# Transformer block with dilated and differential attention and gated feed-forward network

A Trainium2 kernel in Tile, and a series of changes to it. Each change is traced through the code, then its result is given.

The kernel normalises eight token tiles, transposes them, projects queries, keys and values, runs four differential heads and four pairs of dilated heads, and then applies the output projection, a gated feed-forward layer and a final norm. Each fp32 operand of a projection or feed-forward matmul is split into a high and a low `F32R` part, and three partial products accumulate in a PSUM bank; for most pairs the feed-forward layer combines seven block products where a plain scheme would use eight. Attention outputs, bias tables and feed-forward activations pass through DRAM tiles such as `mix_d`, `gtab` and `act_d`. SBUF and PSUM tiles rotate through tagged slots, for example four `mix` slots, eight `x1t` slots and three `S` banks. The scheduler records which instruction writes and reads each tile and generates every semaphore wait, and it assigns slots when the `TileContext` is left.

## The inputs

The reference program's inputs, by name, type and shape:

~~~text
x: float32 [1, 1024, 1024]
g_attn: float32 [1, 1024]
w_in: float32 [1, 1024, 3072]
w_out: float32 [1, 1024, 1024]
rel_bias: float32 [32, 12]
lambda_qk: float32 [1, 4, 64]
subln_g: float32 [1, 128]
g_ffn: float32 [1, 1024]
w_gate_up: float32 [1, 1024, 5632]
w_down: float32 [1, 2816, 1024]
g_final: float32 [1024]
~~~

## The kernel

This version passes the check below.

~~~python
import math
from contextlib import ExitStack
import numpy as np
import concourse.bacc as _bacc
import concourse.bass as bass
import concourse.tile as tile
from concourse import mybir
from concourse._compat import with_exitstack
from concourse.bass_utils import run_bass_kernel_spmd as _run
F32 = mybir.dt.float32
F32R = mybir.dt.float32r
AF = mybir.ActivationFunctionType
ALU = mybir.AluOpType
PSUM = bass.MemoryType.PSUM
DRAM = bass.MemoryType.DRAM
P = 128
S = 1024
D = 1024
KT = D // P
HD = 64
N_DIL = 8
N_DIFF = 4
N_HEADS = N_DIL + N_DIFF
D_FF = 2816
NFF = D_FF // P
N_BUCKETS = 32
MAX_DISTANCE = 2048
DILATIONS = ((128, 1), (512, 4), (2048, 16))
GLEN = 1152
NEG = -1e30
EPS = 1e-6
SUBLN_EPS = 1e-5
FILL = (26.5, 30.6, 20.6, 35.3, 25.7, 29.2)
R2 = 2.0
LAG = 4
T_LAG = 4
POOL_POWER = "f"
TB = 6
SHARED = "f0f2f4f6"
TOKENS = (0, 2, 4, 6, 1, 3, 5, 7)
BANKS = dict(S=3, T=2, O=1, P=2)
LAM_INIT = 0.8 - 0.6 * math.exp(0.0)
def bias_maps():
    dist = np.arange(GLEN) - (P - 1)
    n = np.maximum(dist, 0)
    half = N_BUCKETS // 2
    nf = np.maximum(n, 1).astype(np.float32)
    large = half + (
        np.log(nf / np.float32(half)) / np.float32(math.log(MAX_DISTANCE / half)) * np.float32(half)
    ).astype(np.int32)
    bucket = np.where(n < half, n, np.minimum(large, N_BUCKETS - 1))
    hot = (np.arange(N_BUCKETS)[:, None] == bucket[None]).astype(np.float32)
    count = np.zeros(GLEN, np.int64)
    for window, dil in DILATIONS:
        count += (dist >= 0) & (dist <= window) & (dist % dil == 0)
    rows = []
    for times, heads in ((count, N_DIL), ((dist >= 0).astype(np.int64), N_DIFF)):
        row = np.where(times > 0, np.log(np.maximum(times, 1)), NEG).astype(np.float32)
        rows += [row] * heads
    return np.concatenate([hot, np.stack(rows)]).astype(np.float32)
@with_exitstack
def tile_hybrid_block(
    ctx: ExitStack,
    tc: tile.TileContext,
    x: bass.AP,
    g_attn: bass.AP,
    w_in: bass.AP,
    w_out: bass.AP,
    rel_bias: bass.AP,
    lambda_qk: bass.AP,
    subln_g: bass.AP,
    g_ffn: bass.AP,
    w_gate_up: bass.AP,
    w_down: bass.AP,
    g_final: bass.AP,
    maps: bass.AP,
    eye: bass.AP,
    out: bass.AP,
):
    nc = tc.nc
    mm = nc.tensor.matmul
    cp = ctx.enter_context(tc.tile_pool(name="const", bufs=1))
    wp = ctx.enter_context(tc.tile_pool(name="weights", bufs=2))
    ep = ctx.enter_context(tc.tile_pool(name="end", bufs=1, side="right"))
    ep.tile([P, 56], F32, name="end_pad")
    dp = ctx.enter_context(tc.tile_pool(name="scratch", bufs=1, space=DRAM))
    pp = ctx.enter_context(tc.tile_pool(name="psum", bufs=2, space=PSUM))
    nc.scalar.preload_act_table_set("natural_log_exp_and_others")
    def psum(tag, name):
        return pp.tile([P, 512], F32, tag=tag, bufs=BANKS[tag], name=name)
    def vec(ap, n):
        return ap.partition_broadcast(P) if ap.shape == [n] else ap
    cp.tile([P, 32], F32, name="const_pad")
    ident = cp.tile([P, P], F32, name="ident")
    ones = cp.tile([P, P], F32R, name="ones")
    nhalf = cp.tile([P, 1], F32, name="nhalf")
    nc.vector.memset(nhalf, -0.5)
    sub_eps = cp.tile([P, 1], F32, name="sub_eps")
    nc.vector.memset(sub_eps, SUBLN_EPS)
    gsub = cp.tile([P, 1], F32, name="gsub")
    nlam = cp.tile([P, 1], F32, name="nlam")
    cp.tile([P, 32], F32, name="const_end")
    def broadcast(ap1d, n):
        return bass.AP(tensor=ap1d.tensor, offset=ap1d.offset, ap=[[0, P], [1, n]])
    def split_weights(src, a, name, tag="w", eng=None, parts=None):
        small = tag == "w"
        pool = wp if small else mapp
        raw = pool.tile([P, 1024], F32, tag="raw" if small else "KL", bufs=1 if small else 2, name=f"raw_{name}")
        nc.sync.dma_start(raw.rearrange("p (a b) -> p a b", a=a), src)
        if parts:
            w = parts
        elif small:
            w = [pool.tile([P, 1024], F32R, tag=tag, bufs=4, name=f"w_{name}_{i}") for i in "hl"]
        else:
            both = pool.tile([P, 2, 1024], F32R, tag=tag, name=f"w_{name}")
            w = [both[:, i, :] for i in range(2)]
        nc.scalar.copy(w[0], raw)
        (eng or nc.gpsimd).tensor_tensor(w[1], raw, w[0].bitcast(F32), op=ALU.subtract)
        return [w_.rearrange("p (a b) -> p a b", a=a) for w_ in w]
    def rms_power(st, eps, pool=False):
        m, r = st[:, 0:1], st[:, 1:2]
        nc.vector.tensor_scalar(m, m, 1.0 / D, eps, op0=ALU.mult, op1=ALU.add)
        if pool:
            nc.gpsimd.tensor_tensor(r, m, nhalf, op=ALU.pow)
            return
        u = st[:, 2:3]
        nc.scalar.activation(r, m, AF.Ln)
        nc.scalar.activation(r, r, AF.Exp, scale=-0.5)
        nc.vector.scalar_tensor_tensor(u, r, m, r, op0=ALU.mult, op1=ALU.mult)
        nc.vector.tensor_scalar(u, u, -0.5, 1.5, op0=ALU.mult, op1=ALU.add)
        nc.vector.tensor_tensor(r, r, u, op=ALU.mult)
    def norm(pool, src, g_b, t, name, hn=None):
        st = pool.tile([P, 3], F32, tag="nst", name=f"nst_{name}{t}")
        if hn is None:
            hn = pool.tile([P, D], F32, tag="hn", bufs=3 if name == "a" else LAG, name=f"hn_{name}{t}")
        nc.scalar.activation(hn, src, AF.Square, accum_out=st[:, 0:1])
        rms_power(st, EPS, name in POOL_POWER)
        for half in range(2):
            cols = slice(half * 512, (half + 1) * 512)
            if half and f"{name}{t}" in SHARED:
                nc.scalar.mul(hn[:, cols], src[:, cols], st[:, 1:2])
                nc.gpsimd.tensor_tensor(hn[:, cols], hn[:, cols], g_b[:, cols], op=ALU.mult)
                continue
            nc.vector.scalar_tensor_tensor(
                hn[:, cols], src[:, cols], st[:, 1:2], g_b[:, cols], op0=ALU.mult, op1=ALU.mult
            )
        return hn
    def transpose_in(hn, th, tl, t, name):
        for half in range(2):
            ps = psum("T", f"tp_{name}{t}_{half}")
            for i in range(4):
                k = 4 * half + i
                nc.tensor.transpose(ps[:, i * P : (i + 1) * P], hn[:, k * P : (k + 1) * P], ident)
            pv = ps.rearrange("p (a b) -> p a b", a=4)
            dst = (slice(None), slice(4 * half, 4 * half + 4), slice(t * P, (t + 1) * P))
            nc.scalar.copy(th[dst], pv)
            nc.vector.tensor_tensor(tl[dst], pv, th[dst].bitcast(F32), op=ALU.subtract)
    mapp_cm = tc.tile_pool(name="maps", bufs=2)
    mapp = mapp_cm.__enter__()
    vp_cm = tc.tile_pool(name="values", bufs=4)
    vp = vp_cm.__enter__()
    hp_cm = tc.tile_pool(name="hT", bufs=1, side="right")
    hp = hp_cm.__enter__()
    hTh = hp.tile([P, KT, S], F32R, name="hTh")
    hTl = hp.tile([P, KT, S], F32R, name="hTl")
    mix_d = {
        (w, k, c): dp.tile([2, P, 512], F32, name=f"mix{w}_d{k}_{c}")
        for w in "hl" for k in range(0, KT, 2) for c in range(2)
    }
    gtab = dp.tile([N_HEADS, GLEN], F32, name="gtab")
    w_in_v = w_in[0].rearrange("(k p) n -> p k n", p=P)
    HALF = N_DIL * HD
    QA, KA, VA, QB, KB, VB = (i * HALF for i in range(6))
    def project_v(col0, dil, name, res, ws=None):
        first = ws is not None
        ws = ws or [
            split_weights(w_in_v[:, 4 * i : 4 * i + 4, col0 : col0 + 256], 4, f"v{name}{i}")
            for i in range(2)
        ]
        vts = [vp.tile([P, KT, 2, P], F32R, tag="V", name=f"V{name}_{i}") for i in range(2)]
        for t in range(KT):
            ps = psum("P", f"vps{name}_{t}")
            sl = slice(t * P, (t + 1) * P)
            terms = [
                (l_[:, k, sl], ws[k // 4][w][:, k % 4, :])
                for k in range(KT)
                for l_, w in ((hTh, 0), (hTh, 1), (hTl, 0))
            ]
            if first and t == 0:
                terms = terms[0::3] + terms[2::3] + terms[1::3]
            for n, (l_, r_) in enumerate(terms):
                mm(ps[:, :256], l_, r_, start=n == 0, stop=n == 3 * KT - 1)
            for i in range(2):
                src = ps[:, i * P : (i + 1) * P]
                if not dil:
                    nc.scalar.copy(vts[i][:, t, 0, :], src)
                    nc.vector.tensor_tensor(
                        vts[i][:, t, 1, :], src, vts[i][:, t, 0, :].bitcast(F32), op=ALU.subtract
                    )
                else:
                    for e in range(2):
                        h_ = vts[i][:, t, e, e * HD : (e + 1) * HD]
                        l_ = vts[i][:, t, e, (1 - e) * HD : (2 - e) * HD]
                        s_ = src[:, e * HD : (e + 1) * HD]
                        nc.scalar.copy(h_, s_)
                        nc.vector.tensor_tensor(l_, s_, h_.bitcast(F32), op=ALU.subtract)
            yield 2.6
        res.extend(vts)
    def project_t(col0, name):
        wh, wl = split_weights(w_in_v[:, :, col0 : col0 + P], KT, name)
        for n in range(2):
            ps = psum("P", f"pps{name}_{n}")
            sl = slice(n * 512, (n + 1) * 512)
            i = 0
            for k in range(KT):
                for l_, r_ in ((wh, hTh), (wh, hTl), (wl, hTh)):
                    mm(ps, l_[:, k, :], r_[:, k, sl], start=i == 0, stop=i == 3 * KT - 1)
                    i += 1
            yield sl, ps
    def project_qk(qcol, kcol, name, res):
        qs = mapp.tile([P, 2, S], F32R, tag="QS", name=f"QS{name}")
        kh = mapp.tile([P, 2, S], F32R, tag="KH", name=f"KH{name}")
        kl = mapp.tile([P, 2, S], F32R, tag="KL", name=f"KL{name}")
        for sl, ps in project_t(qcol, f"q{name}"):
            for m in range(2):
                own, other = slice(m * HD, (m + 1) * HD), slice((1 - m) * HD, (2 - m) * HD)
                nc.scalar.mul(qs[own, m, sl], ps[own, :], HD**-0.5)
                nc.vector.scalar_tensor_tensor(
                    qs[other, m, sl],
                    ps[own, :],
                    HD**-0.5,
                    qs[own, m, sl].bitcast(F32),
                    op0=ALU.mult,
                    op1=ALU.subtract,
                )
            yield 5.2
        for sl, ps in project_t(kcol, f"k{name}"):
            for m in range(2):
                own, other = slice(m * HD, (m + 1) * HD), slice((1 - m) * HD, (2 - m) * HD)
                nc.scalar.copy(kh[own, m, sl], ps[own, :])
                nc.vector.tensor_tensor(
                    kl[own, m, sl], ps[own, :], kh[own, m, sl].bitcast(F32), op=ALU.subtract
                )
                for part in (kh, kl):
                    nc.sync.dma_start(part[other, m, sl].bitcast(F32), part[own, m, sl].bitcast(F32))
            yield 5.2
        res.extend((qs, kh, kl))
    def run_all(gen):
        for _ in gen:
            pass
    def mixed(main, fill, ratio):
        due = 0.0
        for cost in main:
            due += cost * ratio
            while due > 0:
                c = next(fill, None)
                if c is None:
                    break
                due -= c
    def mixed_part(main, fill, ratio):
        due = 0.0
        for cost in main:
            due += cost * ratio
            while due > 0:
                c = next(fill, None)
                if c is None:
                    return
                due -= c
        run_all(fill)
    def chain(*gens):
        for g in gens:
            yield from g
    start_cm = tc.tile_pool(name="start", bufs=2)
    sp = start_cm.__enter__()
    xts = {}
    def load_x(t):
        xts[t] = sp.tile([P, D], F32, tag="xt", bufs=3, name=f"xt_{t}")
        nc.sync.dma_start(xts[t], x[0, t * P : (t + 1) * P, :])
    rb = sp.tile([N_BUCKETS, N_HEADS], F32, tag="rb", bufs=1, name="rb")
    load_x(0)
    hot = sp.tile([N_BUCKETS, GLEN], F32, tag="hot", bufs=1, name="hot")
    nc.sync.dma_start(hot, maps[:N_BUCKETS, :])
    nc.sync.dma_start(rb, rel_bias)
    mask = sp.tile([N_HEADS, GLEN], F32, tag="mask", bufs=1, name="mask")
    ga = sp.tile([P, D], F32, tag="ga", bufs=1, name="ga")
    nc.sync.dma_start(ga, broadcast(g_attn[0], D))
    nc.sync.dma_start(mask, maps[N_BUCKETS:, :])
    nc.sync.dma_start(ident, eye)
    ones_f = sp.tile([P, P], F32, tag="ones_f", bufs=1, name="ones_f")
    nc.vector.memset(ones_f, 1.0)
    nc.vector.tensor_copy(ones, ones_f)
    vd = []
    wv = [
        split_weights(
            w_in_v[:, 4 * i : 4 * i + 4, VB : VB + 256], 4, f"vd0{i}", ("QS", "KH")[i], nc.vector if i else None
        )
        for i in range(2)
    ]
    gt = sp.tile([N_HEADS, GLEN], F32, tag="gt", bufs=1, name="gt")
    for c in range(3):
        ps = psum("S", f"gps_{c}")
        cols = slice(c * 384, (c + 1) * 384)
        mm(ps[:N_HEADS, :384], rb, hot[:, cols], start=True, stop=True)
        nc.vector.tensor_tensor(gt[:, cols], ps[:N_HEADS, :384], mask[:, cols], op=ALU.add)
    nc.sync.dma_start(gtab, gt)
    gen_vd = project_v(VB, False, "d0", vd, wv)
    for t in range(KT):
        if t == 0:
            load_x(1)
        if t + 2 < KT:
            load_x(t + 2)
        transpose_in(norm(sp, xts[t], ga, t, "a"), hTh, hTl, t, "a")
        if t > 0:
            next(gen_vd)
    run_all(gen_vd)
    lq = sp.tile([P, 4 * HD], F32, tag="lq", bufs=1, name="lq")
    nc.sync.dma_start(lq, broadcast(lambda_qk[0, 0], 4 * HD))
    nc.sync.dma_start(gsub, subln_g[0].rearrange("(p o) -> p o", o=1))
    nc.vector.tensor_scalar(gsub, gsub, 1.0 - LAM_INIT, None, op0=ALU.mult)
    lst = sp.tile([P, 2], F32, tag="lst", bufs=1, name="lst")
    for i in range(2):
        lo = sp.tile([P, HD], F32, tag="lo", name=f"lo_{i}")
        nc.vector.tensor_tensor_reduce(
            out=lo,
            in0=lq[:, 2 * i * HD : (2 * i + 1) * HD],
            in1=lq[:, (2 * i + 1) * HD : (2 * i + 2) * HD],
            scale=1.0,
            scalar=0.0,
            op0=ALU.mult,
            op1=ALU.add,
            accum_out=lst[:, i : i + 1],
        )
    nc.scalar.activation(lst, lst, AF.Exp)
    nc.vector.tensor_tensor(nlam, lst[:, 1:2], lst[:, 0:1], op=ALU.subtract)
    nc.vector.tensor_scalar(nlam, nlam, -LAM_INIT, None, op0=ALU.add)
    start_cm.__exit__(None, None, None)
    at_cm = tc.tile_pool(name="attn", bufs=2)
    ap_ = at_cm.__enter__()
    def chunks(qb):
        nk = qb + 1
        if nk <= 4:
            return [(0, nk)]
        first = (nk + 1) // 2
        return [(0, first), (first, nk)]
    def load_strip(head):
        strip = ap_.tile([P, S], F32, tag="strip", name=f"strip_{head}")
        nc.sync.dma_start(
            strip, bass.AP(tensor=gtab.tensor, offset=gtab.offset + head * GLEN, ap=[[1, P], [1, S]])
        )
        return strip
    def softmax_parts(qk, m, qb, strip, name):
        qs, kh, kl = qk
        st = ap_.tile([P, 8], F32, tag="st", bufs=8, name=f"st_{name}")
        qsl = slice(qb * P, (qb + 1) * P)
        parts = []
        cs = chunks(qb)
        for c, (a, b) in enumerate(cs):
            n = (b - a) * P
            ks = slice(a * P, b * P)
            ps = psum("S", f"s_{name}_{c}")
            mm(ps[:, :n], qs[:, m, qsl], kh[:, m, ks], start=True, stop=False)
            mm(ps[:, :n], qs[:, m, qsl], kl[:, m, ks], start=False, stop=True)
            tt = ap_.tile([P, 512], F32, tag="t", bufs=TB, name=f"t_{name}_{c}")
            hi = P - 1 + qb * P - a * P
            lo = hi - n
            bias = strip[:, hi : (lo if lo >= 0 else None) : -1]
            nc.vector.tensor_tensor_reduce(
                out=tt[:, :n],
                in0=ps[:, :n],
                in1=bias,
                scale=-1.0,
                scalar=3e38 if c == 0 else st[:, 0:1],
                op0=ALU.add,
                op1=ALU.min,
                accum_out=st[:, c : c + 1],
            )
            parts.append((tt, n, a, b))
        last = len(cs) - 1
        for c, (tt, n, a, b) in enumerate(parts):
            nc.scalar.activation(
                tt[:, :n],
                tt[:, :n],
                AF.Exp,
                bias=st[:, last : last + 1],
                scale=-1.0,
                accum_out=st[:, 2 + c : 3 + c],
            )
        if last:
            nc.vector.tensor_tensor(st[:, 2:3], st[:, 2:3], st[:, 3:4], op=ALU.add)
        nc.vector.reciprocal(st[:, 4:5], st[:, 2:3])
        return parts, st
    def transpose_parts(parts, qb, at, name):
        qo = (qb % 2) * P
        for c, (tt, n, a, b) in enumerate(parts):
            ps = psum("T", f"tp_{name}_{c}")
            for i in range(b - a):
                nc.tensor.transpose(
                    ps[:, i * P : (i + 1) * P], tt[:, i * P : (i + 1) * P], ident
                )
            pv = ps[:, :n].rearrange("p (a b) -> p a b", b=P)
            hi = at[c][0][:, : b - a, qo : qo + P]
            lo = at[c][1][:, : b - a, qo : qo + P]
            nc.scalar.copy(hi, pv)
            nc.vector.tensor_tensor(lo, pv, hi.bitcast(F32), op=ALU.subtract)
    def new_at(g, name):
        n = len(chunks(2 * g + 1))
        return [
            tuple(
                ap_.tile([P, 4, 256], F32R, tag=f"at{w}", bufs=3, name=f"at{w}_{name}_{c}")
                for w in "hl"
            )
            for c in range(n)
        ]
    def values(ps, terms, at, g):
        cs = chunks(2 * g + 1)
        full, half = [], []
        for c, (a, b) in enumerate(cs):
            for kt in range(a, b):
                for w, part in terms(kt):
                    if kt <= 2 * g:
                        full.append((w, at[c][part][:, kt - a, :], slice(0, 256)))
                    else:
                        half.append((w, at[c][part][:, kt - a, P:256], slice(P, 256)))
        todo = full[:-1] + half + full[-1:]
        for i, (w, a_, cols) in enumerate(todo):
            mm(ps[:, cols], w, a_, start=i == 0, stop=i == len(todo) - 1)
    def store_mix(of, kt, g, name):
        mh = ap_.tile([P, 256], F32R, tag="mh", name=f"mh_{name}")
        ml = ap_.tile([P, 256], F32R, tag="ml", name=f"ml_{name}")
        nc.gpsimd.tensor_scalar(mh, of, 1.0, 1.0, op0=ALU.mult, op1=ALU.mult)
        nc.gpsimd.tensor_tensor(ml, of, mh.bitcast(F32), op=ALU.subtract)
        qsl = slice((g % 2) * 256, (g % 2 + 1) * 256)
        for w, src in (("h", mh), ("l", ml)):
            nc.sync.dma_start(mix_d[w, kt - kt % 2, g // 2][kt % 2, :, qsl], src.bitcast(F32))
    def attend_diff(h, qk, vt):
        strip = load_strip(N_DIL + h)
        for g in range(4):
            nm = f"d{h}_{g}"
            at = new_at(g, nm)
            for qb in (2 * g, 2 * g + 1):
                p0, s0 = softmax_parts(qk, 0, qb, strip, f"d{h}_{qb}_0")
                p1, s1 = softmax_parts(qk, 1, qb, strip, f"d{h}_{qb}_1")
                nc.vector.tensor_tensor(s1[:, 5:6], s1[:, 4:5], nlam, op=ALU.mult)
                for (t0, n, a, b), (t1, _, _, _) in zip(p0, p1):
                    nc.gpsimd.tensor_scalar(
                        t0[:, :n], t0[:, :n], s0[:, 4:5], 1.0, op0=ALU.mult, op1=ALU.mult
                    )
                    nc.vector.scalar_tensor_tensor(
                        t0[:, :n], t1[:, :n], s1[:, 5:6], t0[:, :n], op0=ALU.mult, op1=ALU.add
                    )
                transpose_parts(p0, qb, at, f"d{h}_{qb}")
                yield 0.33 * (qb + 1)
            po = psum("O", f"o_{nm}")
            values(
                po,
                lambda kt: ((vt[:, kt, 0, :], 0), (vt[:, kt, 1, :], 0), (vt[:, kt, 0, :], 1)),
                at,
                g,
            )
            of = ap_.tile([P, 256], F32, tag="of", bufs=1, name=f"of_{nm}")
            sq = ap_.tile([P, 256], F32, tag="sq", bufs=1, name=f"sq_{nm}")
            sqh = ap_.tile([P, 256], F32R, tag="mh", name=f"sqh_{nm}")
            sql = ap_.tile([P, 256], F32R, tag="ml", name=f"sql_{nm}")
            nc.scalar.activation(sq, po[:, :256], AF.Square)
            nc.vector.tensor_copy(of, po[:, :256])
            nc.gpsimd.tensor_scalar(sqh, sq, 1.0, 1.0, op0=ALU.mult, op1=ALU.mult)
            nc.gpsimd.tensor_tensor(sql, sq, sqh.bitcast(F32), op=ALU.subtract)
            pm = psum("O", f"m_{nm}")
            mm(pm[:, :256], ones, sqh, start=True, stop=False)
            mm(pm[:, :256], ones, sql, start=False, stop=True)
            nc.scalar.activation(sq, pm[:, :256], AF.Ln, bias=sub_eps, scale=1.0 / P)
            nc.scalar.activation(sq, sq, AF.Exp, scale=-0.5)
            nc.vector.scalar_tensor_tensor(of, of, gsub, sq, op0=ALU.mult, op1=ALU.mult)
            store_mix(of, 4 + h, g, nm)
            yield 0.66 * (g + 1) + 0.2
    def attend_dil(pair, qk, vt):
        strips = [load_strip(2 * pair + e) for e in range(2)]
        for g in range(4):
            nm = f"a{pair}_{g}"
            of = ap_.tile([P, 256], F32, tag="of", bufs=1, name=f"of_{nm}")
            for e in range(2):
                at = new_at(g, f"{nm}_{e}")
                for qb in (2 * g, 2 * g + 1):
                    p0, s0 = softmax_parts(qk, e, qb, strips[e], f"a{pair}_{qb}_{e}")
                    for t0, n, a, b in p0:
                        nc.gpsimd.tensor_scalar(
                            t0[:, :n], t0[:, :n], s0[:, 4:5], 1.0, op0=ALU.mult, op1=ALU.mult
                        )
                    transpose_parts(p0, qb, at, f"a{pair}_{qb}_{e}")
                    yield 0.22 * (qb + 1)
                po = psum("O", f"o_{nm}_{e}")
                values(po, lambda kt: ((vt[:, kt, e, :], 0), (vt[:, kt, e, :], 1)), at, g)
                own, other = slice(e * HD, (e + 1) * HD), slice((1 - e) * HD, (2 - e) * HD)
                nc.scalar.copy(of[own, :], po[other, :256])
                nc.vector.tensor_tensor(of[own, :], po[own, :256], of[own, :], op=ALU.add)
                yield 0.44 * (g + 1)
            store_mix(of, pair, g, nm)
    def qk_dil(pair, res):
        return project_qk(QA + pair * P, KA + pair * P, f"a{pair}", res)
    def qk_diff(h, res):
        return project_qk(QB + h * P, KB + h * P, f"d{h}", res)
    vd2, va, va2 = [], [], []
    qd = [[] for _ in range(4)]
    qa = [[] for _ in range(4)]
    run_all(qk_diff(0, qd[0]))
    fill = chain(
        qk_diff(1, qd[1]),
        project_v(VB + 256, False, "d1", vd2),
        qk_diff(2, qd[2]),
        qk_diff(3, qd[3]),
        project_v(VA, True, "a0", va),
        qk_dil(0, qa[0]),
        qk_dil(1, qa[1]),
        project_v(VA + 256, True, "a1", va2),
        qk_dil(2, qa[2]),
        qk_dil(3, qa[3]),
    )
    next(fill)
    next(fill)
    def need(*results):
        while not all(results):
            next(fill)
    heads = [(attend_diff, h, qd, (vd, vd2)) for h in range(4)]
    heads += [(attend_dil, p, qa, (va, va2)) for p in range(2)]
    for (attend, h, qk, vals), amount in zip(heads, FILL):
        ratio = amount / (24.6 if attend is attend_dil else 19.3)
        need(qk[h], vals[h // 2])
        mixed(attend(h, qk[h], vals[h // 2][h % 2]), fill, ratio)
    need(qa[2], va2)
    a2 = attend_dil(2, qa[2], va2[0])
    mixed_part(a2, fill, R2)
    hp_cm.__exit__(None, None, None)
    xp = ctx.enter_context(tc.tile_pool(name="x1", bufs=8, side="right"))
    mxp = ctx.enter_context(tc.tile_pool(name="mix", bufs=4, side="right"))
    w_out_v = w_out[0].rearrange("(k p) n -> p k n", p=P)
    x1 = {}
    def mix_tiles(k0):
        return [mxp.tile([P, 2, S], F32R, tag="mix", name=f"mix{w}_{k0}") for w in "hl"]
    def load_mix(tiles, k0, c):
        for tl, w in zip(tiles, "hl"):
            nc.sync.dma_start(
                tl[:, :, c * 512 : (c + 1) * 512].bitcast(F32),
                mix_d[w, k0, c].rearrange("k p s -> p k s"),
            )
    n_op = [0]
    def out_proj_group(mix, w, t, n, name):
        sl = slice(t * P, (t + 1) * P)
        cols = slice(n * 512, (n + 1) * 512)
        n_op[0] += name == "l"
        ps = psum("PSPSOS"[n_op[0] % 6] if name == "l" else "P", f"op_{name}_{t}_{n}")
        i = 0
        for k in range(2):
            for l_, r_ in ((mix[0], w[0]), (mix[0], w[1]), (mix[1], w[0])):
                mm(ps, l_[:, k, sl], r_[:, k, :], start=i == 0, stop=i == 5)
                i += 1
        nc.vector.tensor_tensor(x1[t][:, cols], ps, x1[t][:, cols], op=ALU.add)
    def out_weights(k0, n, parts=None):
        return split_weights(w_out_v[:, k0 : k0 + 2, n * 512 : (n + 1) * 512], 2, f"o{k0}_{n}", parts=parts)
    def out_proj(k0, first=False):
        mix = mix_tiles(k0)
        for c in range(2):
            load_mix(mix, k0, c)
        if first:
            for t in TOKENS:
                x1[t] = xp.tile([P, D], F32, tag="x1t", name=f"x1_{t}")
                nc.sync.dma_start(x1[t], x[0, t * P : (t + 1) * P, :])
        for n in range(2):
            w = out_weights(k0, n)
            for t in range(KT):
                out_proj_group(mix, w, t, n, f"{k0}")
                yield 1.3
    fill = chain(out_proj(4, True), out_proj(6), out_proj(0))
    mixed(a2, fill, 1.0)
    mixed(attend_dil(3, qa[3], va2[1]), fill, 1.2)
    run_all(fill)
    at_cm.__exit__(None, None, None)
    vp_cm.__exit__(None, None, None)
    mapp_cm.__exit__(None, None, None)
    h2_cm = tc.tile_pool(name="h2T", bufs=1, reuse_waits="tile")
    h2p = h2_cm.__enter__()
    mid = ctx.enter_context(tc.tile_pool(name="mid", bufs=LAG, side="right", reuse_waits="tile"))
    hB, ops0 = {}, [None, None]
    def h2_tile(i):
        hB[i] = h2p.tile([P, 2, 4, 512], F32R, tag=f"h{i}", name=f"h2_{i}")
    wo_l1 = None
    for i in (1, 6, 7, 5, 2, 4, 3):
        if i == 7:
            wo_l1 = h2p.tile([P, 4, 1024], F32R, tag=f"h{i}", name="wo_l1")
        elif i in (4, 6):
            ops0[i == 4] = h2p.tile([P, 4, 2, 512], F32R, tag=f"h{i}", name=f"ops0_{i}")
        else:
            h2_tile(i)
    x1_d = dp.tile([KT, P, D], F32, name="x1_d")
    x1_v = x1_d.rearrange("(q m) p d -> m p q d", m=2)
    w_gu = w_gate_up[0].rearrange("(k p) n -> p k n", p=P)
    NPAIR = NFF // 2
    act_d = [
        [dp.tile([P, 2, 512], F32, name=f"act_d{p}_{i}") for i in range(7 if p < NPAIR - 1 else 4)]
        for p in range(NPAIR)
    ]
    def split(src, dst, eng):
        nc.scalar.copy(dst[:, 0], src)
        eng.tensor_tensor(dst[:, 1], src, dst[:, 0].bitcast(F32), op=ALU.subtract)
    def left_operands(a11, a12, a21, a22, make, engs, add, ops):
        def one(i, src):
            ops[i] = make(i)
            split(src, ops[i], engs[i % len(engs)])
        one(1, a11)
        one(2, a12)
        one(4, a22)
        add.tensor_tensor(a22, a21, a22, op=ALU.add)
        add.tensor_tensor(a21, a11, a21, op=ALU.subtract)
        add.tensor_tensor(a11, a22, a11, op=ALU.subtract)
        one(6, a11)
        one(7, a21)
        one(5, a22)
        add.tensor_tensor(a12, a12, a11, op=ALU.subtract)
        one(3, a12)
    n_ring = [0]
    def ring(name):
        n = n_ring[0]
        n_ring[0] += 1
        where = "wwwwxxxxhhhh"[n] if n < 12 else "wh"[n % 2]
        if where == "w":
            return wp.tile([P, 2, 512], F32R, tag="w", bufs=4, name=name)
        if where == "x":
            return xp.tile([P, 2, 512], F32R, tag="x1t", name=name)
        return mid.tile([P, 2, 512], F32R, tag="hn", name=name)
    def load_raw(p, up):
        raw = mxp.tile([P, KT, 256], F32, tag="mix", name=f"raw_{'gu'[up]}{p}")
        c0 = up * D_FF + 2 * p * P
        nc.sync.dma_start(raw, w_gu[:, :, c0 : c0 + 256])
        return [raw[:, 4 * k : 4 * k + 4, m * P : (m + 1) * P] for m in range(2) for k in range(2)]
    def as_left(op):
        return op.rearrange("p w (k m) -> p w k m", k=4)
    def gate_up_weights(p, up):
        g, v = nc.gpsimd, nc.vector
        ops = {}
        left_operands(
            *load_raw(p, up),
            lambda i: as_left(ring(f"w{'gu'[up]}{p}_{i}")),
            (g, v, g, g, v, g, g),
            nc.gpsimd,
            ops,
        )
        return ops
    def product(ps, a, b, start=True):
        i = 0
        for k in range(4):
            for l_, r_ in ((0, 0), (0, 1), (1, 0)):
                mm(
                    ps, a[:, l_, k, :], b[:, r_, k, :], start=start and i == 0, stop=i == 11,
                    skip_group_check=not start,
                )
                i += 1
    BANK_SETS = ("SSSO", "TTPP")
    def finish_block(i, c, g):
        if g is None:
            nc.scalar.activation(c[:, i], c[:, i], AF.Silu)
        else:
            nc.vector.tensor_tensor(c[:, i], c[:, i], g[:, i], op=ALU.mult)
    def finish_bank(i, bank, c, g):
        if g is None:
            nc.scalar.activation(c[:, i], bank, AF.Silu)
        else:
            nc.vector.tensor_tensor(c[:, i], bank, g[:, i], op=ALU.mult)
    def gate_up(p, up, ws, bank, c, g=None):
        nm = f"{'gu'[up]}{p}"
        ba = psum(bank[0], f"pa_{nm}")
        product(ba, ws[1], hB[1])
        nc.scalar.copy(c[:, 1], ba)
        yield
        product(ba, ws[2], hB[2], False)
        finish_bank(0, ba, c, g)
        yield
        bb = psum(bank[1], f"pb_{nm}")
        product(bb, ws[6], hB[6])
        nc.vector.tensor_tensor(c[:, 1], bb, c[:, 1], op=ALU.add)
        yield
        bc = psum(bank[2], f"pc_{nm}")
        product(bc, ws[7], hB[7])
        nc.vector.tensor_tensor(c[:, 3], bc, c[:, 1], op=ALU.add)
        yield
        bd = psum(bank[3], f"pd_{nm}")
        product(bd, ws[5], hB[5])
        nc.vector.tensor_tensor(c[:, 3], bd, c[:, 3], op=ALU.add)
        finish_block(3, c, g)
        yield
        product(bc, ws[4], hB[4], False)
        nc.vector.tensor_tensor(c[:, 2], bc, c[:, 1], op=ALU.add)
        finish_block(2, c, g)
        yield
        product(bd, ws[3], hB[3], False)
        nc.vector.tensor_tensor(c[:, 1], bd, c[:, 1], op=ALU.add)
        finish_block(1, c, g)
        yield
    def gate_up_first(up, a, c, g=None):
        nm = f"{'gu'[up]}0"
        for m in range(2):
            ba = psum("SO"[up and m], f"pa_{nm}_{m}")
            product(ba, a[2 * m], hB[1])
            nc.scalar.copy(c[:, 2 * m + 1], ba)
            yield
            product(ba, a[2 * m + 1], hB[2], False)
            finish_bank(2 * m, ba, c, g)
            yield
        for m in range(2):
            bb = psum("SO"[up and m], f"pb_{nm}_{m}")
            product(bb, a[2 * m + 1], hB[3])
            yield
            product(bb, a[2 * m], hB[5], False)
            nc.vector.tensor_tensor(c[:, 2 * m + 1], bb, c[:, 2 * m + 1], op=ALU.add)
            finish_block(2 * m + 1, c, g)
            yield
    def block_tile(p, up):
        return mxp.tile([P, 4, 512], F32, tag="mix", name=f"{('gate', 'act')[up]}_{p}")
    def store_act(p, c):
        def stage(i):
            return xp.tile([P, 2, 512], F32R, tag="x1t", name=f"ao_{p}_{i}")
        a11, a21, a12, a22 = (c[:, i] for i in range(4))
        g, v = nc.gpsimd, nc.vector
        ops = {}
        if p == NPAIR - 1:
            for i, src in enumerate((a11, a12, a21, a22)):
                ops[i + 1] = stage(i)
                split(src, ops[i + 1], (g, v)[i % 2])
        else:
            left_operands(a11, a12, a21, a22, stage, (g, g, v, g, g, v, g), nc.vector, ops)
        for i, op in ops.items():
            nc.sync.dma_start(act_d[p][i - 1], op.bitcast(F32))
    def load_act(p, i, pool, tag, bufs):
        op = pool.tile([P, 2, 512], F32R, tag=tag, bufs=bufs, name=f"oa_{p}_{i}")
        nc.sync.dma_start(op.bitcast(F32), act_d[p][i - 1])
        return op
    def flip(src, i, j, name):
        cols = slice(j * P, (j + 1) * P)
        ps = psum("T", f"tp_{name}")
        for k in range(4):
            nc.tensor.transpose(ps[:, k * P : (k + 1) * P], src[:, k * P : (k + 1) * P], ident)
        pv = ps.rearrange("p (a b) -> p a b", a=4)
        nc.scalar.copy(hB[i][:, 0, :, cols], pv)
        nc.vector.tensor_tensor(
            hB[i][:, 1, :, cols], pv, hB[i][:, 0, :, cols].bitcast(F32), op=ALU.subtract
        )
    LO, HI = slice(0, 512), slice(512, 1024)
    hns, t1s = {}, {}
    def flip_low(j):
        flip(hns[2 * j][:, LO], 1, j, f"b11_{j}")
        flip(hns[2 * j][:, HI], 2, j, f"b21_{j}")
    def flip_high(j):
        if j % 2 == 0:
            t1s[j // 2] = wp.tile([P, 2, 512], F32, tag="raw", bufs=1, name=f"t1_{j}")
        t1 = t1s[j // 2][:, j % 2]
        u, v = hns[2 * j + 1], hns[2 * j]
        nc.vector.tensor_tensor(t1, u[:, LO], v[:, LO], op=ALU.subtract)
        flip(u[:, HI], 3, j, f"b22_{j}")
        flip(t1, 5, j, f"t1_{j}")
    def others(j):
        u, v = hns[2 * j + 1], hns[2 * j]
        g = nc.gpsimd
        g.tensor_tensor(u[:, LO], u[:, HI], u[:, LO], op=ALU.subtract)
        g.tensor_tensor(v[:, LO], u[:, LO], v[:, LO], op=ALU.add)
        g.tensor_tensor(v[:, HI], v[:, HI], v[:, LO], op=ALU.subtract)
    wo = [out_weights(2, 0), out_weights(2, 1, [wo_l1[:, i] for i in range(2)])]
    mix = mix_tiles(2)
    load_mix(mix, 2, 0)
    gf = mid.tile([P, D], F32, tag="gf", bufs=1, name="gf")
    nc.sync.dma_start(gf, broadcast(g_ffn[0], D))
    load_mix(mix, 2, 1)
    raw0 = [load_raw(0, up) for up in range(2)]
    a0 = [[as_left(ops0[up][:, i]) for i in range(4)] for up in range(2)]
    with tc.manual_schedule(engines={mybir.EngineType.PE, mybir.EngineType.Pool}):
        for i, t in enumerate(TOKENS):
            for n in range(2):
                out_proj_group(mix, wo[n], t, n, "l")
            high = xp.tile([P, D], F32, tag="x1t", name=f"hn_f{t}") if t % 2 else None
            hns[t] = norm(mid, x1[t], gf, t, "f", high)
            nc.sync.dma_start(x1_d[t], x1[t])
            if 2 <= i < 6:
                flip_low(i - 2)
            if i >= 3 and i < 7:
                split(raw0[0][i - 3], a0[0][i - 3], nc.gpsimd)
        for i in range(4):
            split(raw0[1][i], a0[1][i], nc.gpsimd)
    with tc.manual_schedule(engines={mybir.EngineType.PE}):
        c0 = [block_tile(0, up) for up in range(2)]
        first = [gate_up_first(up, a0[up], c0[up], c0[0] if up else None) for up in range(2)]
        flip_high(0)
        for i in range(8):
            next(first[i // 4])
            if i % 2 == 0 and i < 6:
                flip_high(1 + i // 2)
        h2_tile(7)
        w1 = [gate_up_weights(1, 0)]
        for j in range(4):
            others(j)
        for i in range(4):
            next(first[0])
            flip(hns[2 * i + 1][:, LO], 7, i, f"t3_{i}")
        h2_tile(6)
        w1.append(gate_up_weights(1, 1))
        for i in range(4):
            next(first[1])
            flip(hns[2 * i][:, LO], 6, i, f"t2_{i}")
        h2_tile(4)
        store_act(0, c0[1])
        gate = block_tile(1, 0)
        steps = gate_up(1, 0, w1[0], BANK_SETS[0], gate)
        for i in range(4):
            next(steps)
            flip(hns[2 * i][:, HI], 4, i, f"t4_{i}")
        for _ in steps:
            pass
    for p in range(1, NPAIR):
        for up in range(2):
            if p == 1 and not up:
                continue
            w_ = w1[1] if p == 1 else gate_up_weights(p, up)
            c = block_tile(p, up)
            if up and p == NPAIR - 1:
                early = {(q, i): load_act(q, i, xp, "x1t", 8) for i in (1, 5) for q in range(2)}
            run_all(gate_up(p, up, w_, BANK_SETS[up], c, gate if up else None))
            if up:
                store_act(p, c)
            else:
                gate = c
    h2_cm.__exit__(None, None, None)
    dn = ctx.enter_context(tc.tile_pool(name="down", bufs=1, reuse_waits="tile"))
    ORDER = (1, 5, 6, 7, 2, 3, 4)
    CYCLE = "SSSTTPPO"
    n_ps = [0]
    def next_bank(name):
        n_ps[0] += 1
        return psum(CYCLE[n_ps[0] % 8], name)
    def raw_down(p):
        raw = mxp.tile([P, 2, D], F32, tag="mix", name=f"raw_d{p}")
        nc.sync.dma_start(raw, w_down[0, 2 * p * P : 2 * (p + 1) * P, :].rearrange("(e p) n -> p e n", p=P))
        return [raw[:, e, n * 512 : (n + 1) * 512] for e in range(2) for n in range(2)]
    def right_operand(blocks, i, p):
        b11, b12, b21, b22 = blocks
        g = nc.gpsimd
        src, eng = {
            1: (b11, g), 5: (b11, g), 6: (b11, g), 7: (b12, nc.vector),
            2: (b21, g), 3: (b22, nc.vector), 4: (b11, g),
        }[i]
        if i == 5:
            g.tensor_tensor(b11, b12, b11, op=ALU.subtract)
        elif i == 6:
            g.tensor_tensor(b11, b22, b11, op=ALU.subtract)
        elif i == 7:
            g.tensor_tensor(b12, b22, b12, op=ALU.subtract)
        elif i == 4:
            g.tensor_tensor(b11, b21, b11, op=ALU.subtract)
        op = ring(f"wd{p}_{i}")
        split(src, op, eng)
        return op
    def load_x1(i, m, n):
        nc.sync.dma_start(acc[i], x1_v[m][:, :, n * 512 : (n + 1) * 512])
    acc = {i: dn.tile([P, 4, 512], F32, name=f"acc{i}") for i in (1, 6, 7, 5, 2, 3, 4)}
    gfin = mid.tile([P, D], F32, tag="gf", bufs=1, name="gfin")
    v, g = nc.vector, nc.gpsimd
    def combine(eng, out_, x_, y_):
        for tq in range(4):
            eng.tensor_tensor(acc[out_][:, tq], acc[x_][:, tq], acc[y_][:, tq], op=ALU.add)
    for c0 in range(0, NPAIR - 1, 2):
        pair = (c0, c0 + 1)
        last = c0 == NPAIR - 3
        raws = [raw_down(p) for p in pair]
        for i in ORDER:
            oa = [early.get((p, i)) or load_act(p, i, dn, "oa", 10) for p in pair]
            if c0 == 0:
                if i == 5:
                    load_x1(7, 1, 1)
                    load_x1(4, 1, 0)
                    for tq in range(4):
                        g.tensor_tensor(acc[4][:, tq], acc[4][:, tq], acc[7][:, tq], op=ALU.subtract)
                elif i == 7:
                    load_x1(2, 0, 0)
                elif i == 2:
                    load_x1(3, 0, 1)
                elif i == 3:
                    nc.sync.dma_start(gfin, broadcast(g_final, D))
            wd = [right_operand(blocks, i, p) for blocks, p in zip(raws, pair)]
            for tq in range(4):
                ps = next_bank(f"d{c0}_{i}_{tq}")
                sl = slice(tq * P, (tq + 1) * P)
                n = 0
                for a, w in zip(oa, wd):
                    for l_, r_ in ((0, 0), (0, 1), (1, 0)):
                        mm(ps, a[:, l_, sl], w[:, r_, :], start=n == 0, stop=n == 5)
                        n += 1
                if c0 == 0 and i in (1, 5, 6):
                    nc.scalar.copy(acc[i][:, tq], ps)
                else:
                    v.tensor_tensor(acc[i][:, tq], ps, acc[i][:, tq], op=ALU.add)
            if last:
                if i == 6:
                    combine(v, 6, 1, 6)
                elif i == 7:
                    combine(v, 7, 6, 7)
                    combine(g, 6, 6, 5)
                    combine(v, 5, 7, 5)
                elif i == 2:
                    combine(g, 2, 1, 2)
                elif i == 3:
                    combine(g, 3, 6, 3)
                elif i == 4:
                    combine(v, 4, 7, 4)
    raw = raw_down(NPAIR - 1)
    wl = []
    for i, src in enumerate(raw):
        wl.append(ring(f"wd{NPAIR - 1}_{i}"))
        split(src, wl[i], nc.gpsimd)
    oal = [load_act(NPAIR - 1, i + 1, dn, "oa", 10) for i in range(4)]
    for m, rows in ((0, (2, 3)), (1, (4, 5))):
        for tq in range(4):
            sl = slice(tq * P, (tq + 1) * P)
            t = 2 * tq + m
            y = xp.tile([P, D], F32, tag="x1t", name=f"y_{t}")
            st = dn.tile([P, 2], F32, tag="fst", bufs=8, name=f"fst_{t}")
            junk = mxp.tile([P, D], F32, tag="mix", name=f"sq_{t}")
            halves = t == KT - 1
            for n, r in enumerate(rows):
                ps = next_bank(f"dl_{t}_{n}")
                i = 0
                for k in range(2):
                    a, w = oal[2 * m + k], wl[2 * k + n]
                    for l_, r_ in ((0, 0), (0, 1), (1, 0)):
                        mm(ps, a[:, l_, sl], w[:, r_, :], start=i == 0, stop=i == 5)
                        i += 1
                cols = slice(n * 512, (n + 1) * 512)
                v.tensor_tensor(y[:, cols], ps, acc[r][:, tq], op=ALU.add)
                if halves:
                    nc.scalar.activation(junk[:, cols], y[:, cols], AF.Square, accum_out=st[:, n : n + 1])
            if halves:
                v.tensor_tensor(st[:, 0:1], st[:, 0:1], st[:, 1:2], op=ALU.add)
            else:
                nc.scalar.activation(junk, y, AF.Square, accum_out=st[:, 0:1])
            rms_power(st, EPS, True)
            for n in range(2):
                cols = slice(n * 512, (n + 1) * 512)
                if n and t < KT - 1:
                    nc.scalar.mul(y[:, cols], y[:, cols], st[:, 1:2])
                    g.tensor_tensor(y[:, cols], y[:, cols], gfin[:, cols], op=ALU.mult)
                else:
                    v.scalar_tensor_tensor(
                        y[:, cols], y[:, cols], st[:, 1:2], gfin[:, cols], op0=ALU.mult, op1=ALU.mult
                    )
                nc.sync.dma_start(out[0, t * P : (t + 1) * P, cols], y[:, cols])
NAMES = (
    "x", "g_attn", "w_in", "w_out", "rel_bias", "lambda_qk", "subln_g", "g_ffn",
    "w_gate_up", "w_down", "g_final",
)
def kernel(**inputs):
    arrays = {n: np.asarray(inputs[n]) for n in NAMES}
    arrays["maps"] = bias_maps()
    arrays["eye"] = np.eye(P, dtype=np.float32)
    nc = _bacc.Bacc("TRN2", target_bir_lowering=False, num_devices=1, dynamic_dma_scratch_size=2048)
    aps = {
        n: nc.dram_tensor(f"in_{n}", a.shape, mybir.dt.from_np(a.dtype), kind="ExternalInput").ap()
        for n, a in arrays.items()
    }
    out = nc.dram_tensor("out_y", (1, S, D), F32, kind="ExternalOutput").ap()
    with tile.TileContext(nc, schedule_with_timeline_sim=True) as tc:
        tile_hybrid_block(tc, *(aps[n] for n in (*NAMES, "maps", "eye")), out)
    res = _run(nc, [{f"in_{n}": a for n, a in arrays.items()}], core_ids=[0])
    return np.asarray(res.results[0]["out_y"]).reshape(1, S, D)
~~~

## The check

Each version is built for the chip and then run in the instruction-level simulator with its race detector on. The run must end, and the outputs must be finite and agree with the reference within bounds. A version can fail by a data race (a PSUM bank conflict among them), a semaphore race, a deadlock, NaN or inf, wrong values, a read of memory that it has not written, or a refusal by the build. The simulator fills memory that was never written with NaN and refuses most reads of bytes that still belong to an earlier tile. Tile gives a tile its slot at its first write; tiles of one tag take their slots in the order in which the code first writes them, while other ready work may be reordered; a deadlock over slots is found when the kernel is built.

## Change 1, to the kernel above

~~~diff
--- before.py
+++ after.py
@@ -99,7 +99,6 @@
     nc.vector.memset(sub_eps, SUBLN_EPS)
     gsub = cp.tile([P, 1], F32, name="gsub")
     nlam = cp.tile([P, 1], F32, name="nlam")
-    cp.tile([P, 32], F32, name="const_end")
     def broadcast(ap1d, n):
         return bass.AP(tensor=ap1d.tensor, offset=ap1d.offset, ap=[[0, P], [1, n]])
     def split_weights(src, a, name, tag="w", eng=None, parts=None):
@@ -134,7 +133,7 @@
         if hn is None:
             hn = pool.tile([P, D], F32, tag="hn", bufs=3 if name == "a" else LAG, name=f"hn_{name}{t}")
         nc.scalar.activation(hn, src, AF.Square, accum_out=st[:, 0:1])
-        rms_power(st, EPS, name in POOL_POWER)
+        rms_power(st, EPS, name in POOL_POWER or name == "a" and t < 2)
         for half in range(2):
             cols = slice(half * 512, (half + 1) * 512)
             if half and f"{name}{t}" in SHARED:
~~~

The change drops the `const_end` tile and sends the first two attention norms through the `ALU.pow` branch of `rms_power` on `nc.gpsimd`. Two things are to be checked: whether `nhalf` and `st[:, 0:1]` are written before that `pow` and `st[:, 1:2]` before `norm` scales by it, and whether the remaining `cp` tiles keep valid, separate addresses without `const_end`.

`nc.vector.memset(nhalf, -0.5)` stands in the setup, before any norm. The new argument `name in POOL_POWER or name == "a" and t < 2` is true for the tokens 0 and 1 of the attention norm as well as for every "f" norm. In `norm`, the `AF.Square` activation writes `st[:, 0:1]`, the vector engine rescales it in place, and `nc.gpsimd.tensor_tensor(r, m, nhalf, op=ALU.pow)` reads it with `nhalf` and writes `st[:, 1:2]`. The function returns before `u`, and `norm` itself does not read `st[:, 2:3]`. Two `scalar_tensor_tensor` instructions then read `st[:, 1:2]`. Each step reads the column that the step before it wrote, so each gets a wait. All operands lie in SBUF, which GpSimd can reach, and a power of -0.5 is the same inverse root.

`const_end` was `[P, 32]` in `F32`, 128 bytes per partition, and its result was not kept, so no instruction names it. `ident`, `ones`, `nhalf`, `sub_eps`, `gsub` and `nlam` are separate tiles that share no slot. Later pools lose no room, and a shift of 128 bytes keeps 4-byte elements aligned.

Verdict: it passes the check.

Result: the version passed the check.

## Change 2, on top of change 1

~~~diff
--- before.py
+++ after.py
@@ -276,38 +276,39 @@
         xts[t] = sp.tile([P, D], F32, tag="xt", bufs=3, name=f"xt_{t}")
         nc.sync.dma_start(xts[t], x[0, t * P : (t + 1) * P, :])
     rb = sp.tile([N_BUCKETS, N_HEADS], F32, tag="rb", bufs=1, name="rb")
-    load_x(0)
     hot = sp.tile([N_BUCKETS, GLEN], F32, tag="hot", bufs=1, name="hot")
-    nc.sync.dma_start(hot, maps[:N_BUCKETS, :])
-    nc.sync.dma_start(rb, rel_bias)
     mask = sp.tile([N_HEADS, GLEN], F32, tag="mask", bufs=1, name="mask")
     ga = sp.tile([P, D], F32, tag="ga", bufs=1, name="ga")
-    nc.sync.dma_start(ga, broadcast(g_attn[0], D))
-    nc.sync.dma_start(mask, maps[N_BUCKETS:, :])
-    nc.sync.dma_start(ident, eye)
+    load_x(0)
+    for dst, src in ((rb, rel_bias), (hot, maps[:N_BUCKETS, :]), (ident, eye), (mask, maps[N_BUCKETS:, :])):
+        nc.scalar.dma_start(dst, src)
     ones_f = sp.tile([P, P], F32, tag="ones_f", bufs=1, name="ones_f")
     nc.vector.memset(ones_f, 1.0)
     nc.vector.tensor_copy(ones, ones_f)
     vd = []
-    wv = [
-        split_weights(
+    def first_weights(i):
+        return split_weights(
             w_in_v[:, 4 * i : 4 * i + 4, VB : VB + 256], 4, f"vd0{i}", ("QS", "KH")[i], nc.vector if i else None
         )
-        for i in range(2)
-    ]
+    wv = [first_weights(0)]
+    nc.sync.dma_start(ga, broadcast(g_attn[0], D))
+    load_x(1)
+    wv.append(first_weights(1))
     gt = sp.tile([N_HEADS, GLEN], F32, tag="gt", bufs=1, name="gt")
+    g_ps = [psum("S", f"gps_{c}") for c in range(3)]
     for c in range(3):
-        ps = psum("S", f"gps_{c}")
-        cols = slice(c * 384, (c + 1) * 384)
-        mm(ps[:N_HEADS, :384], rb, hot[:, cols], start=True, stop=True)
-        nc.vector.tensor_tensor(gt[:, cols], ps[:N_HEADS, :384], mask[:, cols], op=ALU.add)
-    nc.sync.dma_start(gtab, gt)
+        mm(g_ps[c][:N_HEADS, :384], rb, hot[:, c * 384 : (c + 1) * 384], start=True, stop=True)
+    def bias_tables():
+        for c in range(3):
+            cols = slice(c * 384, (c + 1) * 384)
+            nc.vector.tensor_tensor(gt[:, cols], g_ps[c][:N_HEADS, :384], mask[:, cols], op=ALU.add)
+        nc.sync.dma_start(gtab, gt)
     gen_vd = project_v(VB, False, "d0", vd, wv)
     for t in range(KT):
-        if t == 0:
-            load_x(1)
         if t + 2 < KT:
             load_x(t + 2)
+        if t == 3:
+            bias_tables()
         transpose_in(norm(sp, xts[t], ga, t, "a"), hTh, hTl, t, "a")
         if t > 0:
             next(gen_vd)
@@ -819,10 +820,11 @@
             if up and p == NPAIR - 1:
                 early = {(q, i): load_act(q, i, xp, "x1t", 8) for i in (1, 5) for q in range(2)}
             run_all(gate_up(p, up, w_, BANK_SETS[up], c, gate if up else None))
-            if up:
+            if up and p < NPAIR - 1:
                 store_act(p, c)
-            else:
+            elif not up:
                 gate = c
+    last_act = c
     h2_cm.__exit__(None, None, None)
     dn = ctx.enter_context(tc.tile_pool(name="down", bufs=1, reuse_waits="tile"))
     ORDER = (1, 5, 6, 7, 2, 3, 4)
~~~

The change reorders the start loads across `nc.sync` and `nc.scalar`, defers the `gt` additions and `gtab` store to `bias_tables` at `t == 3`, and limits the loop's `store_act` to `p < NPAIR - 1`. Two things are to be checked: whether the three `g_ps` banks stay intact until `bias_tables` reads them, and whether `act_d[NPAIR - 1]` is written before `load_act` reads it.

`BANKS` gives tag `S` three banks, and `g_ps = [psum("S", f"gps_{c}") for c in range(3)]` uses all three. Each matmul writes `[:N_HEADS, :384]` with `start=True`, and `bias_tables` reads exactly that region at `t == 3`. Before that call `transpose_in` draws only on tag `T` and `project_v` only on tag `P`. The next tiles of tag `S` are the score tiles in `softmax_parts`, after the token loop, and they wait for the three additions. The banks stay intact.

`NFF` is 2816 // 128 = 22, so `NPAIR` is 11 and the final pair is 10. `store_act(0, c0[1])` stores pair 0, and the guard `if up and p < NPAIR - 1:` admits pairs 1 to 9. For pair 10 neither branch runs with `up` set, and no line uses `last_act` after `last_act = c`. The sole writer of these DRAM tiles is inside `store_act`.

After the five paired steps, `oal = [load_act(NPAIR - 1, i + 1, dn, "oa", 10) for i in range(4)]` reads four unwritten tiles. The first load, from `act_d[NPAIR - 1][0]`, fetches 128 × 2 × 512 fill values; a chip would fetch leftover data.

Verdict: it produces NaN or inf.

Result: the version produced NaN or inf.

~~~text
NonfiniteError: act_d10_0_6896 has 131072 nan elements, 100%
~~~

## Change 3, to the kernel above

~~~diff
--- before.py
+++ after.py
@@ -820,10 +820,11 @@
             if up and p == NPAIR - 1:
                 early = {(q, i): load_act(q, i, xp, "x1t", 8) for i in (1, 5) for q in range(2)}
             run_all(gate_up(p, up, w_, BANK_SETS[up], c, gate if up else None))
-            if up:
+            if up and p < NPAIR - 1:
                 store_act(p, c)
-            else:
+            elif not up:
                 gate = c
+    last_act = c
     h2_cm.__exit__(None, None, None)
     dn = ctx.enter_context(tc.tile_pool(name="down", bufs=1, reuse_waits="tile"))
     ORDER = (1, 5, 6, 7, 2, 3, 4)
@@ -875,6 +876,7 @@
                     for tq in range(4):
                         g.tensor_tensor(acc[4][:, tq], acc[4][:, tq], acc[7][:, tq], op=ALU.subtract)
                 elif i == 7:
+                    store_act(NPAIR - 1, last_act)
                     load_x1(2, 0, 0)
                 elif i == 2:
                     load_x1(3, 0, 1)
~~~

The change takes the last pair's `store_act` out of the gate-up loop and issues it in the down projection at `c0 == 0`, `i == 7`. Two things are to be checked: whether `last_act` keeps its `mix` slot until that call while `raw_down` takes others, and whether the four `x1t` stages get slots beside `early` and fill `act_d[NPAIR - 1]` before `load_act` reads it.

`last_act` is the tile of `block_tile(10, 1)`, complete once `run_all` has drained the last `gate_up`. Tag `mix` has four slots. The other three recent tiles, the two raw weight tiles and the gate of pair 10, have their last accessors inside the gate-up loop. At `c0 == 0`, `raw_down` asks for two, so with `last_act` three of four are live. The next two are asked for at `c0 == 2`, behind the `store_act` call, and the splits that read `last_act` need nothing from them. The slot is kept until those reads and then freed.

Tag `x1t` has eight slots. `early` holds four, and the last pair takes the branch with four stages, so they need 4 + 4 = 8. The seven stages of pair 9 free themselves as their stores finish, and the products at `i` of 1 and 5, the only readers of `early`, precede 7 in `ORDER`. No circle arises.

The four stores fill `act_d[NPAIR - 1]` with indices 0 to 3. `oal` is loaded after all `c0` steps, and the tracked dependency makes each load wait for its store's completion semaphore, the ordering that the Trainium skill's page "DMA: Bandwidth & Descriptors" requires.

Verdict: it passes the check.

Result: the version passed the check.

## Change 4, on top of change 3

~~~diff
--- before.py
+++ after.py
@@ -876,7 +876,6 @@
                     for tq in range(4):
                         g.tensor_tensor(acc[4][:, tq], acc[4][:, tq], acc[7][:, tq], op=ALU.subtract)
                 elif i == 7:
-                    store_act(NPAIR - 1, last_act)
                     load_x1(2, 0, 0)
                 elif i == 2:
                     load_x1(3, 0, 1)
~~~

The change removes the `store_act(NPAIR - 1, last_act)` call from the `i == 7` step of the down projection. Two things are to be checked: whether all four `act_d[NPAIR - 1]` tiles are written before the `load_act` calls that build `oal`, and whether the `mix` and `x1t` slots still rotate in a valid order for `raw_down`, `junk` and `y`.

The version it starts from admits only pairs below `NPAIR - 1` to `store_act(p, c)` in the gate-up loop, and stores the last pair through the call that this diff deletes. `NPAIR` is 11, so what remains is `store_act(0, c0[1])` and the loop's calls for pairs 1 to 9. `last_act = c` now has no reader. The line `nc.sync.dma_start(act_d[p][i - 1], op.bitcast(F32))` in `store_act` is the only writer of `act_d`, so the four tiles of pair 10 receive no write.

After the paired steps, which read pairs 0 to 9, `oal = [load_act(NPAIR - 1, i + 1, dn, "oa", 10) for i in range(4)]` starts with `act_d[NPAIR - 1][0]`. All its 128 × 2 × 512 elements are still the simulator's fill, and the load breaks there. On a chip the same load would bring leftover HBM data into every `dl_` product.

The slots still rotate. `last_act` now ends with its last gate-up access and frees its `mix` slot for `raw_down` and later `junk`. Pair 10 draws no stages from `x1t`, so the `y` tiles follow `early`, whose readers end at `i` of 5.

Verdict: it produces NaN or inf.

Result: the version produced NaN or inf.

~~~text
NonfiniteError: act_d10_0_6905 has 131072 nan elements, 100%
~~~
